# A change to a kernel

A Trainium2 kernel in raw Bass. Each change is traced through the code before it is run; then its result is given, and at the end why.

## The inputs

From the reference program:

~~~python
D_MODEL = 1024
BATCH = 1
SEQ = 256
DEPTH = 2
PLE_DIM = 256
D_FF = 2816
DA_QK_DIM = 64
DA_V_DIM = 2 * DA_QK_DIM
DA_HEADS = (D_MODEL // 2) // DA_V_DIM
DA_WIDTH = DA_HEADS * DA_V_DIM
SSM_GROUP = 16
SSM_WIDTH = D_MODEL // 4
SSM_GROUPS = SSM_WIDTH // SSM_GROUP
SSM_STATE = 64
SA_HEAD_DIM = 64
SA_WIDTH = D_MODEL // 4
SA_HEADS = SA_WIDTH // SA_HEAD_DIM
IDX_HEADS = 8
IDX_DIM = 32
TOPK_MAX = 256
REL_BUCKETS = 32
REL_MAX_DIST = 128
N_ATT_HEADS = DA_HEADS + SA_HEADS
Q_BLOCK = 128
D_MIX = DA_WIDTH + SSM_WIDTH + SA_WIDTH
ALPHA = (2 * DEPTH) ** 0.25
BETA = (8 * DEPTH) ** -0.25
LN_EPS = 1e-5
IN_SIZES = (DA_HEADS * 2 * DA_QK_DIM, DA_HEADS * 2 * DA_QK_DIM, DA_HEADS * DA_V_DIM,
            SSM_WIDTH,
            SA_HEADS * SA_HEAD_DIM, SA_HEAD_DIM, SA_HEAD_DIM,
            IDX_HEADS * IDX_DIM, IDX_DIM, IDX_HEADS)
IN_COLS = sum(IN_SIZES)
kernel_name = "hybrid_diffattn_s5_dsa_macaron_deepnorm"
~~~

The reference program's inputs, by name, type and shape:

~~~text
x: float32 [1, 256, 1024]
p: float32 [2, 1, 256, 256]
rel_bias: float32 [32, 8]
ffn1_w_gate: float32 [2, 1024, 2816]
ffn1_w_up: float32 [2, 1024, 2816]
ffn1_w_down: float32 [2, 2816, 1024]
ln1_g: float32 [2, 1024]
ln1_b: float32 [2, 1024]
w_in: float32 [2, 1024, 2472]
w_o: float32 [2, 1024, 1024]
da_lam_q1: float32 [2, 64]
da_lam_k1: float32 [2, 64]
da_lam_q2: float32 [2, 64]
da_lam_k2: float32 [2, 64]
da_subln_g: float32 [2, 128]
ssm_lam_re: float32 [2, 16, 64]
ssm_lam_im: float32 [2, 16, 64]
ssm_log_dt: float32 [2, 16]
ssm_b_re: float32 [2, 16, 64, 16]
ssm_b_im: float32 [2, 16, 64, 16]
ssm_c_re: float32 [2, 16, 16, 64]
ssm_c_im: float32 [2, 16, 16, 64]
ssm_d: float32 [2, 256]
ssm_w_glu: float32 [2, 256, 256]
ln2_g: float32 [2, 1024]
ln2_b: float32 [2, 1024]
ffn2_w_gate: float32 [2, 1024, 2816]
ffn2_w_up: float32 [2, 1024, 2816]
ffn2_w_down: float32 [2, 2816, 1024]
ple_w_proj: float32 [2, 256, 1024]
ple_w_gate: float32 [2, 1024, 1024]
ln3_g: float32 [2, 1024]
ln3_b: float32 [2, 1024]
~~~

## The kernel

This version passes the check below. Parts that the changes do not touch are left out, as marked.

~~~python
import math
from contextlib import ExitStack
import numpy as np
import concourse.bass as bass
from concourse import mybir
from concourse.alu_op_type import AluOpType as ALU
F32 = mybir.dt.float32
F32R = mybir.dt.float32r
ACT = mybir.ActivationFunctionType
AX = mybir.AxisListType
P = 128
D_MODEL, SEQ, DEPTH = 1024, 256, 2
PLE_DIM, D_FF = 256, 2816
KT = D_MODEL // P
NT = SEQ // P
# ... lines 16 to 23 left out
LN_EPS = 1e-5
IN_SIZES = (512, 512, 512, SSM_WIDTH, 256, 64, 64, 256, 32, 8)
IN_COLS = sum(IN_SIZES)
C_Q, C_K, C_V, C_U, C_SQ, C_SK, C_SV, C_IQ, C_IK, C_IW = (sum(IN_SIZES[:i]) for i in range(10))
CHUNK = 256
CHUNKS = D_FF // CHUNK
WIN_GROUPS = 6
WIN_COLS = IN_COLS // WIN_GROUPS
assert CHUNKS * CHUNK == D_FF and WIN_COLS * WIN_GROUPS == IN_COLS and WIN_COLS % 2 == 0
A_FFN1, A_WIN = 0, CHUNKS
# ... lines 34 to 37 left out
B_FFN1, B_PROJ = 0, CHUNKS
# ... lines 39 to 68 left out
def build(nc, a):
    ctx = ExitStack()
    with ctx:
# ... lines 72 to 79 left out
        actT_hi, actT_lo = sb("actT_hi", [P, KT, SEQ], F32R), sb("actT_lo", [P, KT, SEQ], F32R)
# ... lines 81 to 84 left out
        gb = sb("gb", [P, 2, D_MODEL])
# ... lines 86 to 105 left out
        lam_consts = sb("lam_consts", [P, 2, DEPTH])
        stats = sb("stats", [P, NT, 2, 6])
        mv = sb("mv", [P, NT, 2])
        var, rstd = sb("var", [P, NT]), sb("rstd", [P, NT])
# ... lines 110 to 122 left out
        lnT = hp_flat[:, 0:2048].rearrange("p (k t) -> p k t", k=KT)
# ... lines 124 to 132 left out
        prod = gb[:, 0, :].rearrange("p (b c t) -> p b c t", b=2, c=2)
        bu_sb = gb[:, 1, :].rearrange("p (a c t) -> p a c t", a=2, c=2)
# ... lines 135 to 141 left out
        ps = ctx.enter_context(nc.psum_tensor("ps", [P, 8, 512], F32))
        GU, ACC, TR, MISC = 0, 2, 6, 7
        LN_BANKS = (0, 1, 6, 7)
        a_loaded = [sem(f"a_loaded{i}") for i in range(2)]
        b_loaded = [sem(f"b_loaded{i}") for i in range(2)]
        a_hi, a_lo, a_used = sem("a_hi"), sem("a_lo"), sem("a_used")
        b_hi, b_lo, b_used = sem("b_hi"), sem("b_lo"), sem("b_used")
# ... lines 149 to 155 stand in the diff
            bu_done bu_out bu_used derot_ready y_ready prod_ready c_done
            das_done das_read da_max da_exp da_a da_turned da_aT da_o da_o_out ss_scaled rms_ready mix_da
            sas_done sas_read sa_max sa_exp sa_turned sa_aT_ready sa_o mix_sa
            y_full gelu_done glu_done glu_act ssm_out mix_turned mixT_hi wo_done
            proj_done gate_done gate_sig ple_done stored""".split()
# ... lines 161 to 171 left out
        def _(sp):
            def load(dst, src, done):
                return sp.dma_start(dst, src).then_inc(done, 16)
            def load_a(L, n, k, srcs):
                for half in range(2):
                    sp.wait_ge(a_lo, L * A_ALL + n * A_UNITS + (k * A_UNITS + 2 * half + 2))
                    for dst, src in srcs(4 * half):
                        load(dst, src, a_loaded[half])
            def load_b(L, m, k, src):
# ... lines 181 to 187 stand in the diff
                            yield (raw_a[:, k0:k0 + 4, i * CHUNK:(i + 1) * CHUNK],
                                   w[L, k0 * P:(k0 + 4) * P, bass.ds(col, CHUNK)]
                                   .rearrange("(k p) f -> p k f", p=P))
                    load_a(L, n, k, srcs)
                def down_rows(n, k, col):
                    load_b(L, n, k, lambda half: down[L, bass.ds(col + half * P, P), :])
                gate_up(0, a0, 0)
                if small_loads:
                    small_loads()
                with sp.Fori(0, CHUNKS - 1) as c:
# ... lines 198 to 203 stand in the diff
                    for k in (k0 + 2, k0):
                        r = pairs[k // 2]
                        yield (raw_a[:, k:k + 2, 0:cols],
                               w[L, r * P:(r + 2) * P, c0:c0 + cols].rearrange("(k p) f -> p k f", p=P))
                return srcs
            def load_norm(L, g, b):
                load(gb[:, 0, :], g[bass.ds(L, 1), :].broadcast_to([P, D_MODEL]), s["gb_loaded"])
                load(gb[:, 1, :], b[bass.ds(L, 1), :].broadcast_to([P, D_MODEL]), s["gb_loaded"])
            load(x[:, :, :], a["x"][0].rearrange("(t p) d -> p t d", p=P), s["x_loaded"])
            with sp.Fori(0, DEPTH) as L:
                def small_loads():
                    load(p_nat[:, :, :], a["p"][L, 0].rearrange("(t p) d -> p t d", p=P), s["p_loaded"])
                    load(dt_row[R_DT:R_DT + 8, :], a["ssm_log_dt"][L].rearrange("(j g) -> j g", g=2), s["dtrow_loaded"])
                    for r, name in ((R_G1, "ln1_g"), (R_B1, "ln1_b"), (R_G2, "ln2_g"), (R_B2, "ln2_b")):
                        load(rows[r:r + 8, :], a[name][L].rearrange("(r c) -> r c", c=P), s["rows_loaded"])
                    for r, name in ((R_RE, "ssm_lam_re"), (R_IM, "ssm_lam_im")):
                        load(rows[r:r + 8, :], a[name][L].rearrange("(j g) p -> j (g p)", g=2), s["rows_loaded"])
                    load(rows[R_D:R_D + 2, :], a["ssm_d"][L].rearrange("(r c) -> r c", c=P), s["rows_loaded"])
                    load(rows[R_SUB:R_SUB + 1, :], a["da_subln_g"][bass.ds(L, 1), :], s["rows_loaded"])
                    for i, name in enumerate(("da_lam_q1", "da_lam_k1", "da_lam_q2", "da_lam_k2")):
                        load(lamv[:, i, :], a[name][bass.ds(L, 1), :].broadcast_to([P, DA_QK]), s["lamv_loaded"])
                    for i, name in enumerate(("ssm_b_re", "ssm_b_im")):
                        load(b_nat[:, i, :, :], a[name][L].rearrange("(j g) p c -> (g p) j c", g=2), s["ssm_loaded"])
# ... lines 227 to 237 stand in the diff
                load_norm(L, a["ln2_g"], a["ln2_b"])
                load_b(L, 0, B_PROJ, lambda half: a["ple_w_proj"][L, half * P:(half + 1) * P, :])
                for i in range(2):
                    load_a(L, 0, A_GATE + i, wide(a["ple_w_gate"], L, i * 512, 512))
# ... lines 242 to 251 stand in the diff
            def load_setup(dst, src, done):
                pool.dma_start(dst, src).then_inc(done, 16)
            pool.memset(ident[:, :], 0.0)
# ... lines 255 to 262 left out
            for layer in range(DEPTH):
# ... lines 264 to 276 left out
            TT(bias[:, :, :], bias[:, :, :], rep(causal[:, :], N_ATT), ADD)
            pool.drain().then_inc(s["bias_ready"], 1)
            def power(L, k):
                for t in range(NT):
                    pool.wait_ge(s["var_ready"], L * 6 + 2 * k + t + 1)
                    TT(rstd[:, t:t + 1], var[:, t:t + 1], mhalf[:, 0:1], ALU.pow).then_inc(s["rs_ready"], 1)
            def update_x(L, k):
                pool.wait_ge(s["gb_loaded"], L * 96 + 32 * (k + 1))
                for t in range(NT):
                    pool.wait_ge(s["z_ready"], L * 6 + 2 * k + t + 1)
                    TT(x[:, t, :], z[:, t, :], gb[:, 0, :], MUL)
                pool.drain()
                for t in range(NT):
                    ins = TT(x[:, t, :], x[:, t, :], gb[:, 1, :], ADD)
                pool.drain().then_inc(s["x_updated"], 1)
                pool.sem_inc(s["gb_used"], 1)
            def rms_power(L, pair):
                pool.wait_ge(s["ss_scaled"], L * 2 + pair + 1)
                q = slice(2 * pair, 2 * pair + 2)
                TT(rms[:, :, q], ss[:, :, q], mhalf[:, 0:4].rearrange("p (t h) -> p t h", t=NT),
                   ALU.pow).then_inc(s["rms_ready"], 1)
            with pool.Fori(0, DEPTH) as L:
# ... lines 299 to 305 stand in the diff
                    pool.drain()
                    for g in range(2):
                        q = slice(64 * g, 64 * g + 64)
# ... lines 309 to 322 left out
                while k < SEQ:
                    for c0 in range(0, min(k, SEQ - 1 - k), 64):
                        m = min(64, k - c0, SEQ - 1 - k - c0)
                        src, dst = slice(1 + c0, 1 + c0 + m), slice(k + 1 + c0, k + 1 + c0 + m)
# ... lines 327 to 335 left out
                        TT(tw_re[:, :, dst], tmp[0], tmp[1], SUB)
                        TT(tw_im[:, :, dst], tmp[2], tmp[3], ADD)
# ... lines 338 to 342 left out
                for n in range(STATE_TILES + 1):
                    if n < STATE_TILES:
# ... lines 345 to 351 left out
                        TT(derot[:, 0, :], rot[:, 0, 0, :], rot[:, 1, 1, :], ADD)
                        TT(derot[:, 1, :], rot[:, 0, 1, :], rot[:, 1, 0, :], SUB)
# ... lines 354 to 363 left out
                    if n == STATE_TILES - 1:
                        rms_power(L, 0)
                rms_power(L, 1)
# ... lines 367 to 379 stand in the diff
            def hi_unit(L, n, k, p, cols=512):
                act.wait_ge(a_loaded[p // 2], L * (A_GROUPS * 32) + n * 32 + (k + 1) * 32)
                act.wait_ge(a_used, L * A_ALL + n * A_UNITS + (k * A_UNITS + p + 1))
                act.activation(hi_a[:, 2 * p:2 * p + 2, 0:cols], raw_a[:, 2 * p:2 * p + 2, 0:cols], ACT.Copy).then_inc(a_hi, 1)
            def hi_b_unit(L, m, k, u):
                act.wait_ge(b_loaded[u], L * (B_GROUPS * 16) + m * 16 + (k + 1) * 16)
                act.wait_ge(b_used, L * B_ALL + m * B_UNITS + (k * B_UNITS + u + 1))
                act.activation(hi_b[:, u, :], raw_b[:, u, :], ACT.Copy).then_inc(b_hi, 1)
            def evict(bank, dst, turned, count, done, scale=None):
                act.wait_ge(s[turned], count)
                act.activation(dst, bank, ACT.Copy).then_inc(s[done], 1)
# ... lines 391 to 399 left out
            def ffn(L, a0, b0, f, following):
                base = f * CHUNKS
                def hidden(c, k):
                    act.wait_ge(a_used, L * A_ALL + c * A_UNITS + (A_UNITS + (a0 + k) * A_UNITS + A_UNITS))
                    act.wait_ge(s["h_turned"], L * 2 * CHUNKS + c + (base + k))
                    for t in range(NT):
                        act.activation(h[:, t, :], ps[:, GU + t, 0:CHUNK], ACT.Sigmoid).then_inc(s["gate_act"], 1)
                def hidden_hi(c, k, dst=hT_hi[:, :, :]):
                    act.wait_ge(s["h_turned"], L * 2 * CHUNKS + c + (base + k + 1))
                    act.activation(dst.rearrange("p a t -> p (a t)"), ps[:, TR, :],
                                   ACT.Copy).then_inc(s["hT_hi_ready"], 1)
                for p in range(3):
                    hi_unit(L, 0, a0 + 1, p)
                hidden(0, 0)
                if not f:
                    evict(ps[:, ACC, :], pT_hi[:, :, :].rearrange("p a t -> p (a t)"), "p_turned", L + 1, "pT_hi_ready")
                hi_unit(L, 0, a0 + 1, 3)
                for u in range(2):
                    hi_b_unit(L, 0, b0, u)
                if not f:
                    parameters(L)
                with act.Fori(1, CHUNKS - 1) as c:
                    hi_unit(L, c, a0 + 1, 0)
                    hidden_hi(c, -1)
                    hi_unit(L, c, a0 + 1, 1)
                    hi_unit(L, c, a0 + 1, 2)
                    hidden(c, 0)
                    hi_unit(L, c, a0 + 1, 3)
                    for u in range(2):
                        hi_b_unit(L, c, b0, u)
                c = CHUNKS - 1
                if following:
                    hi_unit(L, 0, a0 + c + 1, 0)
                hidden_hi(0, c - 1)
                if following:
                    hi_unit(L, 0, a0 + c + 1, 1)
                    hi_unit(L, 0, a0 + c + 1, 2)
                hidden(0, c)
                if following:
                    hi_unit(L, 0, a0 + c + 1, 3)
                hidden_hi(0, c, actT_hi[:, 0:2, :])
                for u in range(2):
                    hi_b_unit(L, 0, b0 + c, u)
            def act_hi(L, k, src, sem_in, count, scale=1.0):
                b = k % 4
                act.wait_ge(s[sem_in], count)
                act.activation(actT_hi[:, 2 * b:2 * b + 2, :].rearrange("p k t -> p (k t)"), src,
                               ACT.Copy).then_inc(s["actT_hi_ready"], 1)
            def norm_turned(L, k, g, b):
                def scaled(i):
                    act.wait_ge(s["turned"], L * 12 + 4 * (k + 1) + i + 1)
                    for kk in range(2):
                        c = 2 * i + kk
                        ins = act.activation(lnT[:, c, :], ps[:, LN_BANKS[i], kk * SEQ:(kk + 1) * SEQ], ACT.Identity,
                                             bias=lp[:, b, c:c + 1], scale=lp[:, g, c:c + 1])
                    ins.then_inc(s["lnT_act"], 1)
                for i in range(4):
                    if i < 2:
# ... lines 458 to 467 stand in the diff
                for i in range(4):
                    act.wait_ge(s["turned"], L * 12 + i + 1)
                    act.activation(actT_hi[:, 2 * i:2 * i + 2, :].rearrange("p k t -> p (k t)"),
                                   ps[:, LN_BANKS[i], :], ACT.Copy).then_inc(s["actT_hi_ready"], 1)
                for p in range(2, 4):
                    hi_unit(L, 0, A_FFN1, p)
                ffn(L, A_FFN1, B_FFN1, 0, True)
                act.wait_ge(s["bc_turned"], L * 2 + 1)
                act.activation(inT[:, :, :, :].rearrange("p a r c -> p (a r c)"), ps[:, MISC, :],
                               ACT.Copy).then_inc(s["in_out"], 1)
                act.wait_ge(s["bc_turned"], L * 2 + 2)
                cT = ps[:, TR, :].rearrange("p (r j c) -> p r j c", r=2, c=32)
                for i, (r, sign) in enumerate(((0, 1.0), (0, -1.0), (1, -1.0))):
                    ins = act.activation(outT[:, :, i, :], cT[:, r, :, :], ACT.Copy, scale=sign)
                ins.then_inc(s["c_out"], 1)
                norm_turned(L, 0, Q_G1, Q_B1)
                def copy_out(bank, dst, turned, count, done):
                    act.wait_ge(s[turned], count)
                    act.activation(dst, bank, ACT.Copy).then_inc(s[done], 1)
# ... lines 487 to 513 left out
                for i in range(WIN_GROUPS):
                    cols = WIN_COLS if i + 1 < WIN_GROUPS else 512
                    hi_unit(L, 0, A_WIN + i + 1, 0, cols)
                    hi_unit(L, 0, A_WIN + i + 1, 1, cols)
                    w_in_middle(i)
                    hi_unit(L, 0, A_WIN + i + 1, 2, cols)
                    c0 = (WIN_GROUPS - 1 - i) * WIN_COLS
                    if i == 0:
                        act.wait_ge(s["actT_ready"], L * 16 + 8)
                    act.wait_ge(s["win_done"], L * WIN_GROUPS + i + 1)
                    for t in range(NT):
                        ins = act.activation(hp[:, t, c0:c0 + WIN_COLS], ps[:, 2 * (i % 2) + t, 0:WIN_COLS], ACT.Copy)
                    ins.then_inc(s["hp_ready"], 1)
                    hi_unit(L, 0, A_WIN + i + 1, 3, cols)
# ... lines 528 to 531 left out
                def mix_hi(n, bank, scale=1.0):
                    act.wait_ge(s["mix_turned"], L * 3 + n + 1)
                    act.activation(actT_hi[:, 2 * n:2 * n + 2, :].rearrange("p k t -> p (k t)"), ps[:, bank, :],
                                   ACT.Copy, scale=scale).then_inc(s["mixT_hi"], 1)
                sub = lp[:, Q_MISC, M_SUB:M_SUB + 1]
                for i in range(UNITS + 3):
# ... lines 538 to 544 left out
                    if 0 <= i - 2 < UNITS:
                        u = i - 2
                        act.wait_ge(s["da_turned"], L * UNITS + u + 1)
                        act.activation(aT[:, u % 2, 0:P * (u % 2 + 1)], ps[:, 4, 0:P * (u % 2 + 1)],
                                       ACT.Copy).then_inc(s["da_aT"], 1)
# ... lines 550 to 566 left out
                    if i in SA_TURN:
                        w = 2 * P * (SA_TURN[i] + 1)
                        for half in range(2):
                            act.wait_ge(s["sa_turned"], L * 4 + 2 * (1 - SA_TURN[i]) + half + 1)
                            act.activation(sa_aT[:, half * 512:half * 512 + w], ps[:, 2 + half, 0:w],
                                           ACT.Copy).then_inc(s["sa_aT_ready"], 1)
# ... lines 573 to 580 left out
                act.activation(actT_hi[:, 6:8, :], ysg, ACT.Copy).then_inc(s["mixT_hi"], 1)
# ... lines 582 to 598 left out
        def _(dve):
            TT, TS, STT = dve.tensor_tensor, dve.tensor_scalar, dve.scalar_tensor_tensor
            MUL, ADD, SUB, MAX = ALU.mult, ALU.add, ALU.subtract, ALU.max
            def flat(t):
                return t.rearrange("p a t -> p (a t)")
            def lo_unit(L, n, k, p, cols=512):
                dve.wait_ge(a_hi, L * A_ALL + n * A_UNITS + (k * A_UNITS + p + 1))
                q = slice(2 * p, 2 * p + 2)
                TT(lo_a[:, q, 0:cols], raw_a[:, q, 0:cols], hi_a[:, q, 0:cols].bitcast(F32), SUB).then_inc(a_lo, 1)
            def lo_b_unit(L, m, k, u):
                dve.wait_ge(b_hi, L * B_ALL + m * B_UNITS + (k * B_UNITS + u + 1))
                TT(lo_b[:, u, :], raw_b[:, u, :], hi_b[:, u, :].bitcast(F32), SUB).then_inc(b_lo, 1)
            re, im = prmT[:, R_RE:R_RE + 8], prmT[:, R_IM:R_IM + 8]
            sm = [small[:, i, :] for i in range(8)]
            def parameters_in(L):
# ... lines 614 to 619 left out
                dve.tensor_reduce(lams[:, 1:2], lamv[:, 2, :], AX.X, ADD).then_inc(s["lam_in"], 1)
                dve.tensor_copy(lp[:, Q_G1:Q_B2 + 1, :], prmT[:, R_G1:R_B2 + 8].rearrange("p (q k) -> p q k", k=8))
                dve.tensor_copy(lp[:, Q_MISC, M_D:M_D + 2], prmT[:, R_D:R_D + 2])
            def parameters(L):
# ... lines 624 to 652 left out
                TS(cos, cos, -2.0, 1.0, MUL, ADD)
# ... lines 654 to 656 left out
                TS(sm[5], sm[5], -1.0, None, ADD)
# ... lines 658 to 663 left out
                TT(sm[0], sm[0], sm[1], ADD)
                TT(sm[6], sm[6], sm[7], SUB)
# ... lines 666 to 669 left out
            def ffn(L, a0, b0, f, following):
# ... lines 671 to 678 left out
                def hidden_lo(c, k, hi=hT_hi[:, :, :], lo=hT_lo[:, :, :]):
                    dve.wait_ge(s["hT_hi_ready"], L * 2 * CHUNKS + c + (base + k + 1))
                    TT(flat(lo), ps[:, TR, :], flat(hi).bitcast(F32), SUB).then_inc(s["hT_ready"], 1)
                for p in range(3):
                    lo_unit(L, 0, a0 + 1, p)
                hidden(0, 0)
                if not f:
                    dve.wait_ge(s["rows_turned"], L + 1)
                    dve.tensor_copy(prmT[:, :], ps[:, ACC + 1, 0:ROWS]).then_inc(s["prm_out"], 1)
                    dve.wait_ge(s["pT_hi_ready"], L + 1)
                    TT(flat(pT_lo[:, :, :]), ps[:, ACC, :], flat(pT_hi[:, :, :]).bitcast(F32), SUB)\
                        .then_inc(s["pT_ready"], 1)
                    parameters_in(L)
                lo_unit(L, 0, a0 + 1, 3)
                for u in range(2):
                    lo_b_unit(L, 0, b0, u)
                if not f:
                    parameters(L)
                with dve.Fori(1, CHUNKS - 1) as c:
                    lo_unit(L, c, a0 + 1, 0)
                    hidden_lo(c, -1)
                    lo_unit(L, c, a0 + 1, 1)
                    lo_unit(L, c, a0 + 1, 2)
                    hidden(c, 0)
                    lo_unit(L, c, a0 + 1, 3)
                    for u in range(2):
                        lo_b_unit(L, c, b0, u)
                c = CHUNKS - 1
                if following:
                    lo_unit(L, 0, a0 + c + 1, 0)
                hidden_lo(0, c - 1)
                if following:
                    lo_unit(L, 0, a0 + c + 1, 1)
                    lo_unit(L, 0, a0 + c + 1, 2)
                hidden(0, c)
                if following:
                    lo_unit(L, 0, a0 + c + 1, 3)
# ... lines 716 to 740 stand in the diff
                    for kk in range(2):
                        c = 2 * i + kk
                        ins = TS(lnT[:, c, :], ps[:, LN_BANKS[i], kk * SEQ:(kk + 1) * SEQ],
                                 lp[:, g, c:c + 1], lp[:, b, c:c + 1], MUL, ADD)
                    ins.then_inc(s["lnT_scaled"], 1)
                base = (4, 8)[k]
                for i in range(4):
                    dve.wait_ge(s["actT_hi_ready"], L * 12 + base + i + 1)
                    q = slice(2 * i, 2 * i + 2)
# ... lines 750 to 755 stand in the diff
            dve.wait_ge(s["causal_set"], 1)
            dve.wait_ge(s["table_turned"], 1)
            dve.tensor_copy(z[0:N_ATT, 0, 0:3 * P], ps[0:N_ATT, 5, 0:3 * P]).then_inc(s["table_out"], 1)
            with dve.Fori(0, DEPTH) as L:
                for p in range(2):
                    lo_unit(L, 0, A_FFN1, p)
                for i in range(4):
                    dve.wait_ge(s["actT_hi_ready"], L * 12 + i + 1)
                    q = slice(2 * i, 2 * i + 2)
                    TT(flat(actT_lo[:, q, :]), ps[:, LN_BANKS[i], :], flat(actT_hi[:, q, :]).bitcast(F32),
                       SUB).then_inc(s["actT_ready"], 1)
                for p in range(2, 4):
                    lo_unit(L, 0, A_FFN1, p)
# ... lines 769 to 771 left out
                ffn(L, A_FFN1, B_FFN1, 0, True)
                dve.wait_ge(s["twiddles"], L + 1)
                norm(L, 0, 2 * ALPHA, 4 * LN_EPS)
                norm_turned(L, 0, Q_G1, Q_B1)
                def index_round(n):
                    qb, half = 1 - n // 2, n % 2
                    N = P * (qb + 1)
                    dve.wait_ge(s["ixs_done"], L * 4 + n + 1)
                    q = slice(4 * half, 4 * half + 4)
                    STT(relu_w[:, q, 0:N], ps[:, 4:6, :].rearrange("p b (h t) -> p (b h) t", h=2)[:, :, 0:N], 0.0,
                        bc(wis[:, qb, q], N), MAX, MUL)
                    dve.drain().then_inc(s["ixs_read"], 1)
                    if half:
                        dve.tensor_reduce(isc[:, qb, 0:N], relu_w[:, :, 0:N].rearrange("p h s -> p s h"), AX.X, ADD)
                        dve.drain()
                        TT(isc[:, qb, 0:N], isc[:, qb, 0:N], causal[:, SEQ - N:SEQ], ADD)
# ... lines 788 to 797 left out
                def scan(n):
# ... lines 799 to 802 left out
                    for c in range(2):
                        dve.tensor_tensor_scan(ys[:, n % 2, c, :], lp[:, Q_MAG, j:j + 1].broadcast_to([P, SEQ]),
                                               derot[:, c, :], 0.0, MUL, ADD)
                    dve.drain().then_inc(s["y_ready"], 1)
                for i in range(WIN_GROUPS):
                    for p in range(4):
                        lo_unit(L, 0, A_WIN + i + 1, p, WIN_COLS if i + 1 < WIN_GROUPS else 512)
# ... lines 810 to 813 left out
                    if i == 0:
                        dve.wait_ge(s["hp_ready"], L * WIN_GROUPS + 1)
# ... lines 816 to 822 left out
                    if i == 1:
                        dve.wait_ge(s["hp_ready"], L * WIN_GROUPS + 2)
# ... lines 825 to 846 left out
                def rms_scaled(pair):
                    dve.wait_ge(s["da_o_out"], L * UNITS + 4 * pair + 4)
                    q = slice(2 * pair, 2 * pair + 2)
                    TS(ss[:, :, q], ss[:, :, q], 1.0 / DA_V, LN_EPS, MUL, ADD).then_inc(s["ss_scaled"], 1)
# ... lines 851 to 856 left out
                for i in range(UNITS + 3):
# ... lines 858 to 890 left out
                    if i in SA_SCORES:
# ... lines 892 to 894 left out
                        for b in range(2):
                            STT(sa_e[:, b::2, 0:N], ps[:, 2 + b, :].rearrange("p (h t) -> p h t", h=2)[:, :, 0:N],
                                SA_DIM ** -0.5, bias[:, DA_HEADS + b::2, SEQ - N:SEQ], MUL, ADD)
                        dve.drain().then_inc(s["sas_read"], 1)
                        TT(sa_e[:, :, 0:N], sa_e[:, :, 0:N], rep(sel[:, qb, 0:N], SA_HEADS), ADD)
# ... lines 900 to 904 left out
                def mix_lo(n, bank, scaled):
                    dve.wait_ge(s["mixT_hi"], L * 4 + n + 1)
                    q = slice(2 * n, 2 * n + 2)
                    hi = flat(actT_hi[:, q, :]).bitcast(F32)
                    if scaled:
                        ins = STT(flat(actT_lo[:, q, :]), ps[:, bank, :], lp[:, Q_MISC, M_SUB:M_SUB + 1], hi, MUL, SUB)
                    else:
                        ins = TT(flat(actT_lo[:, q, :]), ps[:, bank, :], hi, SUB)
                    ins.then_inc(s["actT_ready"], 1)
# ... lines 914 to 920 left out
                for t in range(2):
                    ins = STT(ys2[:, 0, t, :], uT[:, t, :], lp[:, Q_MISC, M_D + t:M_D + t + 1],
                              ps[:, 7, t * SEQ:(t + 1) * SEQ], MUL, ADD)
# ... lines 924 to 927 left out
                TT(actT_lo[:, 6:8, :], ysg, actT_hi[:, 6:8, :].bitcast(F32), SUB).then_inc(s["actT_ready"], 1)
# ... lines 929 to 932 left out
                norm(L, 1, ALPHA, LN_EPS)
# ... lines 934 to 938 left out
                for i in range(2):
                    for p in range(4):
                        lo_unit(L, 0, A_GATE + i + 1, p)
                    for t in range(NT):
                        q = slice(512 * i, 512 * i + 512)
                        dve.wait_ge(s["gate_sig"], L * 4 + 2 * i + t + 1)
                        if i == 0 and t == 0:
                            dve.wait_ge(s["proj_done"], L * 2 + 2)
                        TT(z[:, t, q], z[:, t, q], ps[:, ACC + 2 * t + i, :], MUL)
# ... lines 948 to 960 stand in the diff
                return pe.transpose(out, src, ident[:, :])
            def wait_a(L, n, k, p):
                pe.wait_ge(a_lo, L * A_ALL + n * A_UNITS + (A_UNITS + k * A_UNITS + p + 1))
            def group(L, n, k, bank, cols, middle=None, acts=None):
                for p in range(A_UNITS):
# ... lines 966 to 968 left out
                    for kt in (2 * p, 2 * p + 1):
                        for t in range(NT):
                            q = slice(t * P, (t + 1) * P)
                            ins = mm3(pe, ps[:, bank + t, 0:cols], actT_hi[:, kt, q], actT_lo[:, kt, q],
# ... lines 973 to 976 left out
            def rows2(L, m, k, hi, lo, first, last, done=None, middle=None):
                if not last:
                    for u in range(B_UNITS):
                        pe.wait_ge(b_lo, L * B_ALL + m * B_UNITS + (B_UNITS + k * B_UNITS + u + 1))
                        for t in range(NT):
                            for half in range(2):
                                q, w = slice(t * P, (t + 1) * P), slice(half * 512, half * 512 + 512)
                                ins = mm3(pe, ps[:, ACC + 2 * t + half, :], hi[:, u, q], lo[:, u, q],
# ... lines 985 to 989 left out
                for u in range(B_UNITS):
                    pe.wait_ge(b_lo, L * B_ALL + m * B_UNITS + (B_UNITS + k * B_UNITS + u + 1))
                    for t in range(NT):
                        for half in range(2):
                            q, w = slice(t * P, (t + 1) * P), slice(half * 512, half * 512 + 512)
                            ins = mm3(pe, ps[:, ACC + 2 * t + half, :], hi[:, u, q], lo[:, u, q],
# ... lines 996 to 999 left out
            def ffn(L, a0, b0, f, before_down, after_first=None, acts=None):
                base = f * CHUNKS
                def turn_h(c, k):
                    pe.wait_ge(s["h_ready"], L * 4 * CHUNKS + c * 2 + 2 * (base + k + 1))
                    for u in range(2):
                        for t in range(NT):
                            ins = turn(ps[:, TR, u * SEQ + t * P:u * SEQ + (t + 1) * P], h[:, t, u * P:(u + 1) * P])
                    ins.then_inc(s["h_turned"], 1)
                def gate_up(c, k, middle=None, acts=None):
                    pe.wait_ge(s["h_ready"], L * 4 * CHUNKS + c * 2 + 2 * (base + k))
                    group(L, c, a0 + k, GU, 2 * CHUNK, middle, acts)
                def down(c, k, hi=hT_hi, lo=hT_lo, first=False, last=False, middle=None):
                    pe.wait_ge(s["hT_ready"], L * 2 * CHUNKS + c + (base + k + 1))
                    rows2(L, c, b0 + k, hi, lo, first, last, "ffn_done", middle)
                gate_up(0, 0, acts=acts)
                if after_first:
                    after_first()
                gate_up(0, 1, lambda: turn_h(0, 0))
                before_down()
                down(0, 0, first=True)
                with pe.Fori(2, CHUNKS - 1) as c:
                    gate_up(c, 0, lambda: turn_h(c, -1))
                    down(c, -1)
                c = CHUNKS - 1
                gate_up(0, c, lambda: turn_h(0, c - 1))
                down(0, c - 1, middle=lambda: turn_h(0, c))
                down(0, c, actT_hi, actT_lo, last=True)
            def turn_norm(L, k, src, ready):
                for t in range(NT):
                    ready(t)
                    for i in range(4):
                        for kk in range(2):
                            c = 2 * i + kk
                            ins = turn(ps[:, LN_BANKS[i], kk * SEQ + t * P:kk * SEQ + (t + 1) * P],
                                       src[:, t, c * P:(c + 1) * P])
                        if t == NT - 1:
                            ins.then_inc(s["turned"], 1)
            def wait_act(L, k):
                pe.wait_ge(s["actT_ready"], L * 16 + k)
            pe.sem_inc(a_used, A_UNITS)
            pe.sem_inc(b_used, B_UNITS)
# ... lines 1041 to 1043 left out
                      tw_im[0:REL_BUCKETS, 0:2, :].rearrange("p a t -> p (a t)")[:, 0:3 * P],
                      start=True, stop=True).then_inc(s["table_turned"], 1)
            pe.wait_ge(s["x_loaded"], 16)
# ... lines 1047 to 1053 stand in the diff
                    pe.wait_ge(s["dt_expanded"], L + 1)
                    pe.wait_ge(s["p_loaded"], L * 16 + 16)
                    for u in range(2):
                        for t in range(NT):
                            ins = turn(ps[:, ACC, u * SEQ + t * P:u * SEQ + (t + 1) * P], p_nat[:, t, u * P:(u + 1) * P])
                    ins.then_inc(s["p_turned"], 1)
                    pe.transpose(ps[:, ACC + 1, 0:ROWS], rows[0:ROWS, :], ident[0:ROWS, 0:ROWS])\
                        .then_inc(s["rows_turned"], 1)
                def small_out():
                    pe.wait_ge(s["prm_out"], L + 1)
                    pe.wait_ge(s["pT_ready"], L + 1)
                ffn(L, A_FFN1, B_FFN1, 0, small_out, turn_small, acts=0)
                pe.wait_ge(s["b_ready"], L + 1)
                for half in range(2):
                    for part in range(2):
                        ins = turn(ps[:, MISC, (2 * half + part) * P:(2 * half + part + 1) * P],
                                   b_exp[:, part, 4 * half:4 * half + 4, :].rearrange("p j c -> p (j c)"))
# ... lines 1071 to 1073 left out
                for part in range(2):
                    for half in range(2):
                        ins = turn(ps[:, TR, (2 * part + half) * P:(2 * part + half + 1) * P],
                                   c_exp[:, part, half, :, :].rearrange("p q d -> p (q d)"))
                ins.then_inc(s["bc_turned"], 1)
                pe.wait_ge(s["in_out"], L + 1)
                pe.wait_ge(s["c_out"], L + 1)
                turn_norm(L, 1, z, lambda t: pe.wait_ge(s["z_ready"], L * 6 + t + 1))
                def turn_block(bank, c, t, src, c0):
                    return turn(ps[:, bank, c * SEQ + t * P:c * SEQ + (t + 1) * P], src[:, t, c0:c0 + P])
                def turn_pair(bank, src, c0, done):
                    for u in range(2):
                        for t in range(NT):
                            ins = turn_block(bank, u, t, src, c0 + u * P)
# ... lines 1088 to 1092 left out
                def index_round(n):
                    qb, half = 1 - n // 2, n % 2
# ... lines 1095 to 1099 left out
                    for b in range(2):
                        r = 32 * (2 * half + b)
# ... lines 1102 to 1105 left out
                def bu(n):
# ... lines 1107 to 1113 left out
                    r = slice(32 * (j % 4), 32 * (j % 4) + 32)
# ... lines 1115 to 1118 left out
                def states_out(n):
# ... lines 1120 to 1123 left out
                    r = slice(32 * (j % 4), 32 * (j % 4) + 32)
# ... lines 1125 to 1128 left out
                def w_in_middle(i):
                    if i == 1:
                        pe.wait_ge(s["hp_ready"], L * WIN_GROUPS + 1)
# ... lines 1132 to 1134 left out
                    if i == 2:
                        pe.wait_ge(s["hp_ready"], L * WIN_GROUPS + 2)
# ... lines 1137 to 1140 left out
                    if i == 3:
                        pe.wait_ge(s["ix_out"], L * 6 + 5)
                        pe.wait_ge(s["hp_ready"], L * WIN_GROUPS + 3)
# ... lines 1144 to 1148 left out
                    if i == 5:
                        pe.wait_ge(s["hp_ready"], L * WIN_GROUPS + 5)
# ... lines 1151 to 1153 left out
                for i in range(WIN_GROUPS):
                    if i >= 2:
                        pe.wait_ge(s["hp_ready"], L * WIN_GROUPS + i - 1)
# ... lines 1157 to 1171 left out
                pe.wait_ge(s["hp_ready"], L * WIN_GROUPS + WIN_GROUPS)
# ... lines 1173 to 1176 left out
                for i in range(UNITS + 3):
# ... lines 1178 to 1225 left out
                    if i in SA_TURN:
# ... lines 1227 to 1229 left out
                        for half in range(2):
                            for b in range(2 * (qb + 1)):
                                hd, kb = 2 * half + b // (qb + 1), b % (qb + 1)
                                ins = turn(ps[:, 2 + half, b * P:(b + 1) * P], sa_e[:, hd, kb * P:(kb + 1) * P])
# ... lines 1234 to 1261 left out
                def project(i, kt, t):
                    q = slice(t * P, (t + 1) * P)
                    return mm3(pe, ps[:, ACC + 2 * t + i, :], actT_hi[:, kt, q], actT_lo[:, kt, q],
# ... lines 1265 to 1274 left out
                for t in range(NT):
                    for kt in range(KT):
                        if t == 0 and kt % 2 == 0:
                            wait_a(L, 0, A_WO + 1, kt // 2)
                        ins = project(1, kt, t)
                        if t == NT - 1 and kt % 2 and kt < KT - 1:
                            ins.then_inc(a_used, 1)
                    ins.then_inc(s["ffn_done"], 1)
                pe.drain().then_inc(a_used, 1)
                turn_norm(L, 2, z, lambda t: pe.wait_ge(s["z_ready"], L * 6 + 2 + t + 1))
                pe.wait_ge(s["acc_read"], L * 6 + 4)
                rows2(L, 0, B_PROJ, pT_hi, pT_lo, True, True, "proj_done")
                for i in range(2):
                    group(L, 0, A_GATE + i, (GU, TR)[i], 512, acts=12 if i == 0 else None)
                    pe.drain().then_inc(s["gate_done"], 1)
                pe.wait_ge(s["gate_sig"], L * 4 + 2)
                ffn(L, A_FFN2, B_FFN2, 1, lambda: pe.wait_ge(s["ple_done"], L * 4 + 4))
INS = ["x", "p", "rel_bias", "ffn1_w_gate", "ffn1_w_up", "ffn1_w_down", "ln1_g", "ln1_b", "w_in", "w_o",
# ... lines 1293 to 1311 left out
~~~

## The check

Each version is built for the chip and then run in the instruction-level simulator with its race detector on. The run must end, and the outputs must be finite and agree with the reference within bounds. A version can fail by a data race, a semaphore race, a deadlock, NaN or inf, wrong values, a read of memory that it has not written, or a refusal by the build. The simulator fills memory that was never written with NaN and refuses most reads of bytes that still belong to an earlier tile.

## Change 1, to the kernel above

~~~diff
--- before.py
+++ after.py
@@ -149,7 +149,7 @@
         names = """x_loaded rows_loaded dtrow_loaded lamv_loaded sel_loaded ssm_loaded glu_loaded p_loaded
             gb_loaded gb_used ident_set causal_set dt_expanded rows_turned prm_out table_turned table_out table_stored
             bias_loaded bias_ready dt_exp sin_in sin_out lam_in lam_exp lp_ready
-            x_ready x_half turned lnT_scaled lnT_act actT_hi_ready actT_ready p_turned pT_hi_ready pT_ready
+            x_ready turned lnT_scaled lnT_act actT_hi_ready actT_ready p_turned pT_hi_ready pT_ready
             gate_act h_ready h_turned hT_hi_ready hT_ready ffn_done acc_read var_ready rs_ready z_ready
             twiddles b_ready c_ready bc_turned in_out c_out x_updated
             win_done hp_ready kdup_ready ix_turned ix_out qk_turned qk_out ixs_done ixs_read sel_ready
@@ -181,7 +181,7 @@
                 for half in range(2):
                     sp.wait_ge(b_lo, L * B_ALL + m * B_UNITS + (k * B_UNITS + half + 1))
                     load(raw_b[:, half, :], src(half), b_loaded[half])
-            def ffn(L, gate, up, down, a0, b0, small_loads=None):
+            def ffn(L, gate, up, down, a0, b0, small_loads=None, following=None):
                 def gate_up(n, k, col):
                     def srcs(k0):
                         for i, w in enumerate((gate, up)):
@@ -198,6 +198,8 @@
                     col = sp.snap(c * CHUNK)
                     gate_up(c, a0 + 1, col + CHUNK)
                     down_rows(c, b0, col)
+                if following:
+                    following()
                 down_rows(0, b0 + CHUNKS - 1, D_FF - CHUNK)
             def wide(w, L, c0, cols, pairs=(0, 2, 4, 6)):
                 def srcs(k0):
@@ -227,11 +229,14 @@
                     for i, name in enumerate(("ssm_c_re", "ssm_c_im")):
                         load(c_nat[:, i, :, :], a[name][L].rearrange("(t g) c p -> (g c) t p", t=2), s["ssm_loaded"])
                     load(glu[:, :, :], a["ssm_w_glu"][L].rearrange("(t p) c -> p t c", p=P), s["glu_loaded"])
-                ffn(L, a["ffn1_w_gate"], a["ffn1_w_up"], a["ffn1_w_down"], A_FFN1, B_FFN1, small_loads)
+                def load_w_in(i):
+                    load_a(L, 0, A_WIN + i, wide(a["w_in"], L, (WIN_GROUPS - 1 - i) * WIN_COLS, WIN_COLS))
+                ffn(L, a["ffn1_w_gate"], a["ffn1_w_up"], a["ffn1_w_down"], A_FFN1, B_FFN1, small_loads,
+                    lambda: load_w_in(0))
                 sp.wait_ge(s["gb_used"], L * 3)
                 load_norm(L, a["ln1_g"], a["ln1_b"])
-                for i in range(WIN_GROUPS):
-                    load_a(L, 0, A_WIN + i, wide(a["w_in"], L, (WIN_GROUPS - 1 - i) * WIN_COLS, WIN_COLS))
+                for i in range(1, WIN_GROUPS):
+                    load_w_in(i)
                 for i in range(2):
                     load_a(L, 0, A_WO + i, wide(a["w_o"], L, i * 512, 512, MIX_ROWS))
                 sp.wait_ge(s["actT_ready"], L * 16 + 12)
@@ -242,10 +247,10 @@
                 sp.wait_ge(s["gb_used"], L * 3 + 2)
                 load_norm(L, a["ln3_g"], a["ln3_b"])
                 ffn(L, a["ffn2_w_gate"], a["ffn2_w_up"], a["ffn2_w_down"], A_FFN2, B_FFN2)
-            sp.wait_ge(s["x_ready"], DEPTH)
-            sp.wait_ge(s["x_half"], DEPTH)
-            load(a["out"][0].rearrange("(t p) d -> p t d", p=P), x[:, :, :], s["stored"])
-            sp.wait_ge(s["stored"], 16)
+            for t in range(NT):
+                sp.wait_ge(s["x_ready"], DEPTH * NT + t + 1)
+                load(a["out"][0][t * P:(t + 1) * P, :], x[:, t, :], s["stored"])
+            sp.wait_ge(s["stored"], NT * 16)
         @block.gpsimd
         def _(pool):
             TT, MUL, ADD, SUB = pool.tensor_tensor, ALU.mult, ALU.add, ALU.subtract
@@ -299,7 +304,7 @@
                 pool.wait_ge(s["lp_ready"], L + 1)
                 pool.wait_ge(s["ssm_loaded"], L * 64 + 64)
                 fre, fim = bc(lp[:, Q_FRE, :], SSM_GROUP), bc(lp[:, Q_FIM, :], SSM_GROUP)
-                pool.wait_ge(s["x_ready"], L)
+                pool.wait_ge(s["x_ready"], L * NT + NT)
                 for part, (f0, f1, op) in enumerate(((fre, fim, SUB), (fim, fre, ADD))):
                     TT(b_tmp[:, 0, :, :], b_nat[:, 0, :, :], f0, MUL)
                     TT(b_tmp[:, 1, :, :], b_nat[:, 1, :, :], f1, MUL)
@@ -367,13 +372,7 @@
                 power(L, 1)
                 update_x(L, 1)
                 power(L, 2)
-                pool.wait_ge(s["gb_loaded"], L * 96 + 96)
-                pool.wait_ge(s["z_ready"], L * 6 + 6)
-                TT(x[:, 1, :], z[:, 1, :], gb[:, 0, :], MUL)
-                pool.drain()
-                TT(x[:, 1, :], x[:, 1, :], gb[:, 1, :], ADD)
-                pool.drain().then_inc(s["x_half"], 1)
-                pool.wait_ge(s["x_ready"], L + 1)
+                pool.wait_ge(s["x_ready"], L * NT + 2 * NT)
                 pool.sem_inc(s["gb_used"], 1)
         @block.scalar
         def _(act):
@@ -458,10 +457,10 @@
                         act.wait_ge(s["lnT_scaled"], L * 4 + 2 * k + i + 1)
                     else:
                         act.wait_ge(s["lnT_act"], L * 4 + 2 * k + i - 1)
+                    act.activation(actT_hi[:, 2 * i:2 * i + 2, :], lnT[:, 2 * i:2 * i + 2, :],
+                                   ACT.Copy).then_inc(s["actT_hi_ready"], 1)
                     if i + 2 < 4:
                         scaled(i + 2)
-                    act.activation(actT_hi[:, 2 * i:2 * i + 2, :], lnT[:, 2 * i:2 * i + 2, :],
-                                   ACT.Copy).then_inc(s["actT_hi_ready"], 1)
             with act.Fori(0, DEPTH) as L:
                 for p in range(2):
                     hi_unit(L, 0, A_FFN1, p)
@@ -716,25 +715,38 @@
                 hidden_lo(0, c, actT_hi[:, 0:2, :], actT_lo[:, 0:2, :])
                 for u in range(2):
                     lo_b_unit(L, 0, b0 + c, u)
+            def residual(L, k, t, coef, eps):
+                dve.wait_ge(s["ffn_done"], L * 6 + 2 * k + t + 1)
+                for half in range(2):
+                    q = slice(512 * half, 512 * half + 512)
+                    STT(z[:, t, q], x[:, t, q], coef, ps[:, ACC + 2 * t + half, :], MUL, ADD)
+                dve.drain().then_inc(s["acc_read"], 1)
+                if t == 1 and k < 2:
+                    normalise(L, k, 0)
+                for half in range(2):
+                    dve.bn_stats(stats[:, t, half, :], z[:, t, 512 * half:512 * half + 512])
+                dve.drain()
+                dve.bn_aggr(mv[:, t, :], stats[:, t, :, :].rearrange("p a b -> p (a b)"))
+                dve.drain()
+                TS(var[:, t:t + 1], mv[:, t, 1:2], eps, None, ADD).then_inc(s["var_ready"], 1)
+            def normalise(L, k, t):
+                dve.wait_ge(s["rs_ready"], L * 6 + 2 * k + t + 1)
+                TS(z[:, t, :], z[:, t, :], mv[:, t, 0:1], rstd[:, t:t + 1], SUB, MUL).then_inc(s["z_ready"], 1)
             def norm(L, k, coef, eps):
-                def normalise(t):
-                    dve.wait_ge(s["rs_ready"], L * 6 + 2 * k + t + 1)
-                    TS(z[:, t, :], z[:, t, :], mv[:, t, 0:1], rstd[:, t:t + 1], SUB, MUL).then_inc(s["z_ready"], 1)
                 for t in range(NT):
-                    dve.wait_ge(s["ffn_done"], L * 6 + 2 * k + t + 1)
-                    for half in range(2):
-                        q = slice(512 * half, 512 * half + 512)
-                        STT(z[:, t, q], x[:, t, q], coef, ps[:, ACC + 2 * t + half, :], MUL, ADD)
-                    dve.drain().then_inc(s["acc_read"], 1)
-                    if t == 1:
-                        normalise(0)
-                    for half in range(2):
-                        dve.bn_stats(stats[:, t, half, :], z[:, t, 512 * half:512 * half + 512])
-                    dve.drain()
-                    dve.bn_aggr(mv[:, t, :], stats[:, t, :, :].rearrange("p a b -> p (a b)"))
-                    dve.drain()
-                    TS(var[:, t:t + 1], mv[:, t, 1:2], eps, None, ADD).then_inc(s["var_ready"], 1)
-                normalise(1)
+                    residual(L, k, t, coef, eps)
+                normalise(L, k, 1)
+            def last_norm(L):
+                for t in range(NT):
+                    residual(L, 2, t, 2.0, 4 * LN_EPS)
+                    if t == 0:
+                        dve.wait_ge(s["gb_loaded"], L * 96 + 96)
+                    STT(z[:, t, :], z[:, t, :], mv[:, t, 0:1], gb[:, 0, :], SUB, MUL)
+                dve.drain()
+                for t in range(NT):
+                    dve.wait_ge(s["rs_ready"], L * 6 + 5 + t)
+                    STT(x[:, t, :], z[:, t, :], rstd[:, t:t + 1], gb[:, 1, :], MUL, ADD)\
+                        .then_inc(s["x_ready"], 1)
             def norm_turned(L, k, g, b):
                 for i in (0, 1):
                     dve.wait_ge(s["turned"], L * 12 + 4 * (k + 1) + i + 1)
@@ -750,6 +762,7 @@
                     TT(actT_lo[:, q, :], lnT[:, q, :], actT_hi[:, q, :].bitcast(F32), SUB).then_inc(s["actT_ready"], 1)
             dve.sem_inc(a_lo, A_UNITS)
             dve.sem_inc(b_lo, B_UNITS)
+            dve.sem_inc(s["x_ready"], NT)
             dve.wait_ge(s["ident_set"], 1)
             dve.tensor_reduce(parity[:, :], ident[:, :].rearrange("p (g q d) -> p q g d", q=2, d=SSM_GROUP),
                               AX.XY, ADD)
@@ -948,13 +961,7 @@
                         dve.drain()
                         STT(x[:, t, q], x[:, t, q], ALPHA, z[:, t, q], MUL, ADD).then_inc(s["ple_done"], 1)
                 ffn(L, A_FFN2, B_FFN2, 1, False)
-                norm(L, 2, 2.0, 4 * LN_EPS)
-                dve.drain()
-                dve.wait_ge(s["gb_loaded"], L * 96 + 96)
-                TT(x[:, 0, :], z[:, 0, :], gb[:, 0, :], MUL)
-                dve.drain()
-                TT(x[:, 0, :], x[:, 0, :], gb[:, 1, :], ADD)
-                dve.drain().then_inc(s["x_ready"], 1)
+                last_norm(L)
         @block.tensor
         def _(pe):
             def turn(out, src):
@@ -1047,7 +1054,7 @@
             pe.wait_ge(s["table_out"], 1)
             with pe.Fori(0, DEPTH) as L:
                 def input_ready(t):
-                    pe.wait_ge(s["x_ready" if t == 0 else "x_half"], L)
+                    pe.wait_ge(s["x_ready"], L * NT + t + 1)
                 turn_norm(L, 0, x, input_ready)
                 def turn_small():
                     pe.wait_ge(s["rows_loaded"], L * 128 + 128)
~~~

### Trace

1. The diff's hunks in order:
   - Names: `x_half` is removed.
   - sp `ffn`: takes `following`, called before the last `down_rows`; `load_w_in(0)` moves there (raw_a, a_loaded).
   - sp tail: two stores, waits x_ready at `DEPTH * NT + t + 1`, stored at 32.
   - pool: the x_ready wait becomes `L * NT + NT`. The layer tail loses its x[:, 1] update, its gb_loaded wait and its z_ready wait `L * 6 + 6`; it now waits x_ready `L * NT + 2 * NT`, then increments gb_used.
   - act `norm_turned`: the copy to actT_hi comes before `scaled(i + 2)`.
   - dve: `norm` is split into `residual`, `normalise` and `norm`; new `last_norm` (z, x, gb, mv, rstd); x_ready is seeded with NT.
   - dve layer end: `last_norm(L)` replaces `norm(L, 2, ...)` and the x[:, 0] update.
   - pe: `input_ready` waits x_ready `L * NT + t + 1`.

2. Moved load. `load_a` for k = A_WIN = 11 waits a_lo for 44 + 2 and 44 + 4 (plus the layer base). The seed is 4, so this needs `lo_unit` of group 10, pairs 0 to 3. DVE does group 10 in the trip c = 9 of its loop, as `a0 + 1` plus c. Before its b units, that trip needs only down rows up to 9, and the SP loop (c = 0..9) has issued those. Down row 10 is needed only in the tail, at `lo_b_unit(L, 0, b0 + c, u)`. Nothing waits in a circle here. `load_w_in(1)` onward keeps its place after `load_norm`.

3. x_ready counts. The seed makes 2, and each layer adds 2 through `.then_inc(s["x_ready"], 1)`. PE waits 1, 2 in layer 0 and 3, 4 in layer 1. Pool waits 2 and then 4 in layer 0, 4 and then 6 in layer 1. SP waits 5 and 6, with a final value of 6. Every wait is reachable. All increments come from the DVE queue, which the Trainium skill describes as strict FIFO. In layer 0 PE reads x only after `pe.wait_ge(s["x_loaded"], 16)`, so the seed does not release unloaded data.

4. `norm_turned` on act. For i = 0 the copy reads lnT chunks 0 and 1 after lnT_scaled, then `scaled(2)` writes chunks 4 and 5. For i = 2 the wait is lnT_act at base + 1, which `scaled(2)` raised; for i = 3 it is base + 2, from `scaled(3)`. The chunks are disjoint and the counts match; the reorder is harmless.

5. `last_norm` in layer 0. Does the in-place STT on z race with bn_stats, or read a stale mv? `residual` has `dve.drain()` after bn_stats and again after bn_aggr, so both are finished. The gb_loaded wait at 96 covers all six loads of the layer. z is drained before the second STT. The rstd wait `L * 6 + 5 + t` gives 5 and 6, equal to power's k = 2 increments. For t = 1, `normalise` is skipped by `k < 2`. The operands are one tensor, one [P, 1] fp32 scalar and one tensor, all in SBUF at partition 0, legal for VectorE.

6. gb reuse. At the layer tail Pool raises gb_used only after x_ready reaches `L * NT + 2 * NT`, that is, once both final STTs have completed. SP waits `gb_used` at `L * 3` before the next ln1 load, so the rows are not overwritten while being read.

7. The removed block on DVE: which increments went with `norm(L, 2, ...)`? Old `norm` for each k incremented ffn-side acc_read twice, var_ready twice and z_ready twice. Now acc_read and var_ready still come from `residual` for k = 2: six per layer each. rs_ready comes from `power(L, 2)`: still six per layer. z_ready is incremented only in `normalise`, by `.then_inc(s["z_ready"], 1)`. For k = 2 that is never called: `residual` guards it with `k < 2`, `last_norm` does not call it, and its two STT lines carry none or x_ready.

8. So z_ready rises by 4 per layer: 2 for k = 0 and 2 for k = 1. Were the waits rescaled? No hunk touches them. `update_x` still has `pool.wait_ge(s["z_ready"], L * 6 + 2 * k + t + 1)`. PE still has `turn_norm(L, 1, z, lambda t: pe.wait_ge(s["z_ready"], L * 6 + t + 1))` and the one with `L * 6 + 2 + t + 1`. The stride of 6 fitted the old three norms at two each exactly, so the printed increments were the whole count.

9. Run by hand. Layer 0: `normalise` takes z_ready to 1 and 2 for k = 0; PE waits 1 and 2, pool 1 and 2. For k = 1: 3 and 4; waits 3 and 4. All met. `last_norm` leaves it at 4. The layer ends, x_ready is 4, and gb_used rises.

10. Layer 1: PE passes x_ready at 3 and 4 and does ffn1. DVE runs `norm(L, 0, ...)`: ffn_done, var_ready and rs_ready at 7 and 8 are all reached, and z_ready becomes 5 and then 6. PE then waits z_ready at 6 + 0 + 1 = 7. Pool in `update_x(L, 0)` also waits 7.

11. Can anything raise it to 7? The next increments are in `norm(L, 1, ...)`, later on DVE. Before that DVE enters `norm_turned`, which waits turned at `L * 12 + 4 * (k + 1) + i + 1` = 17. After layer 0 turned is 12, and layer 1's first `turn_norm` makes 16. The 17th comes from PE's second `turn_norm`, which is stuck at 7. DVE waits on PE and PE on DVE; ACT also waits for turned 17 in `scaled`. The printed loops are plain `Fori` with counts scaled by L, with no reset of z_ready. The cycle is closed.

12. Remaining place: the SP stores. `out[0][t*P:(t+1)*P, :]` against `x[:, t, :]` matches [128, 1024], and stored reaches 32. They are never reached, though, since SP needs x_ready 5.

13. Weighing. No race or illegal operand was found in layer 0, and the x_ready protocol closes. The lost pair of z_ready increments is certain on every schedule, because DEPTH is 2 and the second layer's waits still use a stride of 6 against 4 supplied. The forecast is that the first layer completes and the second stops after its first FFN, with PE and Pool waiting for z_ready 7 at a value of 6, and DVE and ACT waiting for turned 17.

Verdict before the run: it deadlocks (chance of passing: 3 in 100).

### Result

The version deadlocked.

~~~text
DeadlockException: Deadlock detected!
simulate(): machine quiescent with 26 timeline(s) still parked — deadlock:
  core 0 I-1100: parked on SemWait { wait: SyncWait { sync_type: semaphore, id: 138, ant_name: Some("lnT_scaled"), wait_mode: sem_ge_reg, wait_value: None, wait_reg: Some("Activation_tmp_1097") }, receive_overhead_ns: 8 }
  core 0 I-2038: parked on SemWait { wait: SyncWait { sync_type: semaphore, id: 137, ant_name: Some("turned"), wait_mode: sem_ge_reg, wait_value: None, wait_reg: Some("DVE_tmp_2035") }, receive_overhead_ns: 7 }
  core 0 I-3260: parked on SemWait { wait: SyncWait { sync_type: semaphore, id: 154, ant_name: Some("z_ready"), wait_mode: sem_ge_reg, wait_value: None, wait_reg: Some("PE_tmp_3257") }, receive_overhead_ns: 29 }
[cut]
~~~

## Trying a fix

Steps 7 to 11 found it: PE parks on `z_ready`, DVE on `turned`. ACT's printed wait is `lnT_scaled`, a follower of DVE; the list is cut. Restoring two increments in `last_norm` fits every stride-6 wait, any left-out one included; rescaling printed waits might not.

~~~diff
--- before.py
+++ after.py
@@ -742,5 +742,5 @@
                     if t == 0:
                         dve.wait_ge(s["gb_loaded"], L * 96 + 96)
-                    STT(z[:, t, :], z[:, t, :], mv[:, t, 0:1], gb[:, 0, :], SUB, MUL)
+                    STT(z[:, t, :], z[:, t, :], mv[:, t, 0:1], gb[:, 0, :], SUB, MUL).then_inc(s["z_ready"], 1)
                 dve.drain()
                 for t in range(NT):
~~~

Each layer again raises `z_ready` six times, so layer 1 starts at 6 and its first `normalise` gives the 7 that PE and Pool await. The new increments follow all earlier ones on the DVE queue, and no printed wait counts 5 or 6 alone, so a semaphore race is unlikely. The remaining risk is a second fault in layer 1 or the stores, never reached before; the `x_ready` counts there close at 5 and 6. Passing is likely. Chance of passing: 88 in 100.

The patched version passed the check.

The pass confirms that six `z_ready` increments a layer let both layers and the stores finish; the patched version was not run on a chip. The patch cures the fault. It keeps `last_norm`, the moved load and the per-tile stores, and adds no wait. The words "any left-out one included" are a guess at lines not shown: the pass shows only that no such line broke. The printed waits could instead be rescaled from `L * 6` to `L * 4`; a left-out wait could still use the stride of 6.

## Why change 1 failed

The deciding rule comes from the code: in a loop whose waits scale with `L`, the increments a layer must equal the stride of the waits. Before the change, `norm` ran for three values of k and called `normalise` for both tiles each time, which kept the stride of 6 true. A chip (not run) would hang too; the Trainium skill's page "Debugging Trainium Hangs" names an unsatisfiable semaphore wait as a cause.

The trace in hindsight. The cause is the right one; steps 7 to 11 decided it.

Step 11 is false in "ACT also waits for turned 17 in `scaled`", and step 13 repeats it. ACT's `norm_turned` first waits `lnT_scaled` at `L * 4 + 2 * k + i + 1` = 5; the message names that semaphore but gives no count. Its first `scaled` call is `scaled(2)`, which would need `turned` at 12 + 4 + 2 + 1 = 19.

The pass supports the conclusions of steps 2 to 6 under the simulator, since the patched version keeps the moved load, the `x_ready` counts and the arithmetic of `last_norm`. The message gives no values, so the 7 of PE and the 17 of DVE rest on the count by hand, and so does all of Pool's wait, which no printed line names.

To carry over. When a change drops some calls of a helper that increments a semaphore inside a layer loop, recount its increments per layer and compare them with the stride in every remaining wait, running the second layer by hand.
